# A change to a kernel

A Trainium2 kernel in Tile for eight cores. Each change is traced through the code before it is run; then its result is given, and at the end why.

## The inputs

From the reference program:

~~~python
D_MODEL = 2048
BATCH = 1
SEQ = 256
DEPTH = 1
CTX_LEN = 256
GRID_W = 64
Q_BLOCK = 128
ROPE_THETA = 10000.0
NORM_EPS = 1e-6
MLA_HEADS = 8
MLA_Q_LORA = 768
MLA_KV_LORA = 512
MLA_NOPE = 128
MLA_ROPE = 64
MLA_V = 128
GQA_HEADS = 8
GQA_KV_HEADS = 2
GQA_HEAD_DIM = 128
D_FF = 5632
CONV_W = 3
N_BRANCH = 2
KV_COLS = MLA_KV_LORA + MLA_ROPE + 2 * GQA_KV_HEADS * GQA_HEAD_DIM
Q_COLS = MLA_Q_LORA + GQA_HEADS * GQA_HEAD_DIM
GATE_COLS = N_BRANCH * D_MODEL
IN_COLS = KV_COLS + Q_COLS + GATE_COLS
KV_SPLITS = [MLA_KV_LORA, MLA_KV_LORA + MLA_ROPE, MLA_KV_LORA + MLA_ROPE + GQA_KV_HEADS * GQA_HEAD_DIM]
kernel_name = "hybrid_mla_gqa_convffn_dit_prefix"
_drawn_inputs = setup_float32
def setup_float32(seed: int = 0) -> dict:
    key = jax.random.key(0)
    ks = jax.random.split(key, 24)
    f32 = jnp.float32
    def nrm(k, shape, scale):
        return jax.random.normal(k, shape, f32) * scale
    def gain(k, shape):
        return 1.0 + 0.01 * jax.random.normal(k, shape, f32)
    L, D = DEPTH, D_MODEL
    return {
        "x": nrm(ks[0], (BATCH, SEQ, D), 1.0),
        "c": nrm(ks[1], (BATCH, D), 1.0),
        "ctx": nrm(ks[2], (BATCH, CTX_LEN, D), 1.0),
        "c_ctx": nrm(ks[3], (D,), 0.5),
        "w_ada": nrm(ks[4], (L, D, 6 * D), 0.5 * D ** -0.5),
        "b_ada": nrm(ks[5], (L, 6 * D), 0.01),
        "norm1_g": gain(ks[6], (L, D)),
        "w_in": nrm(ks[7], (L, D, IN_COLS), D ** -0.5),
        "mla_q_norm_g": gain(ks[8], (L, MLA_Q_LORA)),
        "w_q_up": nrm(ks[9], (L, MLA_Q_LORA, MLA_HEADS * (MLA_NOPE + MLA_ROPE)), MLA_Q_LORA ** -0.5),
        "mla_kv_norm_g": gain(ks[10], (L, MLA_KV_LORA)),
        "w_kv_up": nrm(ks[11], (L, MLA_KV_LORA, MLA_HEADS * (MLA_NOPE + MLA_V)), MLA_KV_LORA ** -0.5),
        "gqa_q_norm_g": gain(ks[12], (L, GQA_HEAD_DIM)),
        "gqa_k_norm_g": gain(ks[13], (L, GQA_HEAD_DIM)),
        "w_br_a": nrm(ks[14], (L, MLA_HEADS * MLA_V, D), (MLA_HEADS * MLA_V) ** -0.5),
        "w_br_b": nrm(ks[15], (L, GQA_HEADS * GQA_HEAD_DIM, D), (GQA_HEADS * GQA_HEAD_DIM) ** -0.5),
        "w_out": nrm(ks[16], (L, D, D), D ** -0.5),
        "norm2_g": gain(ks[17], (L, D)),
        "w_up": nrm(ks[18], (L, D, 2 * D_FF), D ** -0.5),
        "conv_w": nrm(ks[19], (L, CONV_W, 2 * D_FF), CONV_W ** -0.5),
        "conv_b": nrm(ks[20], (L, 2 * D_FF), 0.01),
        "w_down": nrm(ks[21], (L, D_FF, D), D_FF ** -0.5),
        "final_norm_g": gain(ks[22], (D,)),
    }
def setup_float32(seed=0):
    import zlib
    import numpy as np
    out = dict(_drawn_inputs(seed))
    spreads = {}
    factors = {'ctx': 4.397,
     'c_ctx': 3.467,
     'b_ada': 6.384,
     'norm1_g': 8.0,
     'mla_q_norm_g': 8.0,
     'w_q_up': 4.285,
     'mla_kv_norm_g': 8.0,
     'gqa_q_norm_g': 8.0,
     'gqa_k_norm_g': 8.0,
     'norm2_g': 8.0,
     'conv_b': 8.0,
     'final_norm_g': 5.664}
    for name, (base, spread) in spreads.items():
        noise = np.random.default_rng([zlib.crc32(name.encode()), seed]).standard_normal(out[name].shape)
        drawn = base * np.exp(spread * noise) if base else spread * noise
        out[name] = __import__('jax').numpy.asarray(drawn.astype(out[name].dtype))
    for name, factor in factors.items():
        out[name] = (out[name] * factor).astype(out[name].dtype)
    return out
def setup_inputs():
    return {k: jnp.asarray(v).astype(jnp.bfloat16) for k, v in setup_float32(0).items()}
~~~

## The kernel

This version passes the check below.

~~~python
import numpy as np
import ml_dtypes
import concourse.bass as bass
import concourse.tile as tile
from concourse import mybir
F32 = mybir.dt.float32
BF = mybir.dt.bfloat16
H = mybir.dt.float16
I32 = mybir.dt.int32
ACT = mybir.ActivationFunctionType
ALU = mybir.AluOpType
AX = mybir.AxisListType
P = 128
EPS = 1e-6
RG = [list(range(8))]
def input_shard_spec():
    m = ("core_a", "core_b", "hbm")
    return {
        "ctx": (None, m, None),
        "c": (None, m),
        "c_ctx": (m,),
        "w_ada": (None, m, None),
        "w_q_up": (None, None, m),
        "w_kv_up": (None, None, m),
        "w_br_a": (None, None, m),
        "w_br_b": (None, None, m),
        "w_out": (None, None, m),
        "w_down": (None, m, None),
        "final_norm_g": (m,),
    }
def _tables():
    t = np.arange(256)
    row, col = (t // 64).astype(np.float32), (t % 64).astype(np.float32)
    def cs(rot):
        half = rot // 2
        inv = np.float32(10000.0) ** (-np.arange(0, half, 2, dtype=np.float32) / np.float32(half))
        q = rot // 4
        C = np.zeros((rot, 256), np.float32)
        S = np.zeros((rot, 256), np.float32)
        R = np.zeros((rot, rot), np.float32)
        for a in range(2):
            ang = (row if a == 0 else col)[None, :] * inv[:, None]
            for pr in range(2):
                sl = slice(a * 2 * q + pr * q, a * 2 * q + pr * q + q)
                C[sl] = np.cos(ang)
                S[sl] = np.sin(ang)
            for i in range(q):
                R[a * 2 * q + i, a * 2 * q + q + i] = -1.0
                R[a * 2 * q + q + i, a * 2 * q + i] = 1.0
        return C, S, R
    Ca, Sa, Ra = cs(64)
    Cb, Sb, Rb = cs(128)
    I = np.eye(128, dtype=np.float32)
    one = np.ones((128, 128), np.float32)
    dup = np.zeros((128, 128), np.float32)
    dup[:64, :64] = np.eye(64)
    dup[:64, 64:] = np.eye(64)
    rotk = np.zeros((128, 128), np.float32)
    rotk[:64, :64] = Ra.T
    rotk[:64, 64:] = Ra.T
    blk = np.kron(np.eye(32, dtype=np.float32), np.ones((4, 4), np.float32))
    c1 = np.concatenate([I, one, blk], 1)
    c2 = np.concatenate([Rb.T, Cb, Sb, dup, rotk, np.concatenate([Ca, Sa], 0), np.concatenate([Ca, Ca], 0),
                         np.concatenate([Sa, Sa], 0)], 1)
    return c1.astype(np.float16), c2.astype(np.float16)
def kernel(tc, ins, outs):
    nc = tc.nc
    out = outs[0]
    c1np, c2np = _tables()
    c1d = nc.inline_tensor(c1np, name="const_a")
    c2d = nc.inline_tensor(c2np, name="const_b")
    sy, ve, sc, pe, gp = nc.sync, nc.vector, nc.scalar, nc.tensor, nc.gpsimd
    r_sc = sc.partition_id()
    r_pe = pe.partition_id()
    r_ve = ve.partition_id()
    r_gp = gp.partition_id()
    from contextlib import ExitStack
    with ExitStack() as es:
        es.enter_context(tc.manual_schedule(engines={mybir.EngineType.SP, mybir.EngineType.PE, mybir.EngineType.Activation}))
        sb = es.enter_context(tc.tile_pool(name="sb", bufs=1))
        ps = es.enter_context(tc.tile_pool(name="ps", bufs=1, space=bass.MemoryType.PSUM))
        wk = es.enter_context(tc.tile_pool(name="wk", bufs=2))
        def T(shape, dt, name, tag=None):
            return sb.tile(shape, dt, name=name, tag=tag or name)
        def mm_bank(name="mmb"):
            return ps.tile([P, 512], F32, name=name, tag="mm", bufs=6)
        def tr_bank(dt, n, name="trb"):
            return ps.tile([P, n], dt, name=name, tag="tr", bufs=2)
        G1 = T([P, 8224], H, "G1")
        G2 = T([P, 6240], H, "G2")
        G3 = T([P, 4160], H, "G3")
        g_ada1 = T([P, 8, 64], F32, "g_ada1")
        g_ada2 = T([P, 512], F32, "g_ada2")
        def blk(G, lo, n):
            return G[:, lo:lo + 8 * n].rearrange("p (r f) -> p r f", r=8)
        g_xn = [blk(G1, 4096 * i, 512) for i in range(2)]
        g_y = [blk(G1, 2048 * i, 256) for i in range(2)]
        g_f = [blk(G1, 4096 + 2064 * i, 258) for i in range(2)]
        g_u = blk(G2, 0, 520)
        g_c = blk(G2, 4160, 260)
        g_m = [blk(G2, 2048 * i, 256) for i in range(2)]
        g_o = [blk(G3, 2048 * i, 256) for i in range(2)]
        g_x1 = [blk(G3, 2080 * i, 260) for i in range(2)]
        g_a2, g_a5, g_ag = blk(g_ada2, 0, 16), blk(g_ada2, 128, 32), blk(g_ada2, 384, 16)
        def dep(ins_, after):
            for a in after:
                tc.add_manual_dep(ins_.ins, a.ins.name, mybir.DependencyInfo(mybir.DependencyClass.Sync, mybir.DependencyReason.DATA),
                                  reason="queue order")
        held = {"ctl": []}
        def load(dst, src, after=(), eng=None):
            i = (eng or sy).dma_start(out=dst, in_=src)
            dep(i, list(after))
            return i
        c1 = T([P, 384], H, "c1")
        xr = T([P, 2, 512], BF, "xr")
        load(xr[:, 0, :], ins["x"][0, bass.ds(r_sc * 32, 32), :].rearrange("t (q f) -> (t q) f", q=4), eng=sc)
        sc.preload_act_table_set("natural_log_exp_and_others")
        load(c1[:], c1d[:])
        load(xr[:, 1, :], ins["ctx"][0].rearrange("t (q f) -> (t q) f", q=4))
        cc_ = T([P, 2, 2], BF, "cc")
        load(cc_[:, 0, :], ins["c"][0].rearrange("(p j) -> p j", j=2))
        load(cc_[:, 1, :], ins["c_ctx"][:].rearrange("(p j) -> p j", j=2))
        wada_d = ins["w_ada"][0].rearrange("(p j) c -> p j c", j=2)
        adaw = []
        for ch in range(6):
            adaw.append(T([P, 2, 2048], BF, "adaw%d" % ch, tag=["A1", "A0", "A2", "A3", "big5", "wu0"][ch]) if ch < 2 else None)
        def load_ada(ch, after=()):
            if ch >= 2:
                adaw[ch] = T([P, 2, 2048], BF, "adaw%d" % ch, tag=["A1", "A0", "A2", "A3", "big5", "wu0"][ch])
            return load(adaw[ch][:], wada_d[:, :, ch * 2048:(ch + 1) * 2048], after)
        load_ada(1)
        load_ada(0)
        ident, ones = c1[:, 0:128], c1[:, 128:256]
        idb = T([P, P], BF, "idb")
        id32 = T([P, P], F32, "id32")
        blk32 = T([P, P], F32, "blk32")
        ve.tensor_copy(blk32[:], c1[:, 256:384])
        ve.tensor_copy(idb[:], ident)
        ve.tensor_copy(id32[:], ident)
        v1 = T([112, P], BF, "v1")
        load(v1[0:96, :], ins["b_ada"][0].rearrange("(b p) -> b p", p=P))
        load(v1[96:112, :], ins["norm1_g"][0].rearrange("(b p) -> b p", p=P))
        v2 = T([17, P], BF, "v2")
        ve.memset(v2[:], 1.0)
        r0 = 0
        voff = {}
        for n, k in (("mla_kv_norm_g", 4), ("gqa_k_norm_g", 1), ("gqa_k_norm_g", 1), (None, 2),
                     ("mla_q_norm_g", 6), (None, 2), ("gqa_q_norm_g", 1)):
            if n is not None:
                load(v2[r0:r0 + k, :], ins[n][0].rearrange("(b p) -> b p", p=P))
                voff.setdefault(n, (0, r0))
            r0 += k
        assert r0 == 17
        r_sp = sy.partition_id()
        win = ins["w_in"][0].rearrange("(j p) c -> p j c", p=P)
        wu = [T([P, 16, 256], BF, "wu0"), T([P, 16, 128], BF, "wu2"), T([P, 16, 128], BF, "wu3")]
        uc = bass.ds((r_sp // 2) * 256 + (r_sp // 4) * 64, 256)
        load(wu[0][:, 0:8], win[:, 0:8, uc])
        es.enter_context(nc.allow_low_precision(reason="fp16 activations"))
        cm = tc.collective(replica_groups=RG, sems=18, shared_outs=[G1[:], G2[:], G3[:], g_ada1[:], g_ada2[:]])
        cc = es.enter_context(cm)
        sems = list(cc.sems)
        def gather(dst, src, i, a2a=False):
            kw = dict(rearrange="R p S f -> S p R f") if a2a else dict(repeat="R p f -> S p R f")
            if src.dtype == H:
                src, d32 = src.bitcast(F32), dst.bitcast(F32)
            else:
                d32 = dst
            inc = cc.remote_dma_broadcast_einops(d32, src, remote_sem=sems[i], **kw)
            cc.wait_inc(sems[i], inc, acquire=[dst])
        epst = T([P, 3], F32, "epst")
        for i, f in enumerate((1.0, 128.0, 192.0)):
            ve.memset(epst[:, i:i + 1], EPS * f)
        def rsqrt(dst, src, scale, kind=0):
            f = (1.0, 128.0, 192.0)[kind]
            sc.activation(dst, src, ACT.Ln, bias=epst[:, kind:kind + 1], scale=scale * f)
            sc.activation(dst, dst, ACT.Exp, scale=-0.5)
        def warm(n, rhs=None):
            pw = ps.tile([P, 512], F32, name="pw", tag="tr", bufs=2)
            for _ in range(n):
                pe.matmul(pw[:, 0:256], ident, c1[:, 0:256] if rhs is None else rhs, start=True, stop=True)
        ss = T([P, 2], F32, "ss")
        dg = T([P, 2, 128], H, "dg")
        xnt = T([P, 1024], H, "xnt", tag="rbc")
        rs = T([P, 2], F32, "rs")
        px = []
        ce = T([P, 4], F32, "ce")
        ccf = cc_[:].rearrange("p v j -> p (v j)")
        sc.activation(ce[:], ccf, ACT.Exp, scale=-1.0)
        for v in (0, 1):
            sq = wk.tile([P, 512], H, name="sqx", tag="pp")
            sc.activation(sq[:], xr[:, v, :], ACT.Square, accum_out=ss[:, v:v + 1])
        pss_ = tr_bank(F32, 512, "pss_")
        pe.matmul(pss_[:, 0:2], blk32[:], ss[:], start=True, stop=True)
        rsqrt(rs[:], pss_[:, 0:2], 1.0 / 2048)
        for v in range(2):
            ve.tensor_scalar_mul(dg[:, v, :], ident, rs[:, v:v + 1])
        for v in range(2):
            pxv = mm_bank("pxv")
            for b in range(4):
                pe.matmul(pxv[:, b * 128:(b + 1) * 128], xr[:, v, b * 128:(b + 1) * 128], dg[:, v, :], start=True, stop=True)
            px.append(pxv)
        for h in range(2):
            for v in range(2):
                o = xnt[:, h * 512:(h + 1) * 512].rearrange("p (q b v t) -> p v q b t", q=2, b=4, v=2)[:, v]
                i = px[v][:].rearrange("p (b t q) -> p q b t", b=4, q=4)[:, 2 * h:2 * h + 2]
                for q in range(2):
                    if v == 0:
                        ve.tensor_copy(o[:, q], i[:, q])
                    else:
                        sc.activation(o[:, q], i[:, q], ACT.Copy)
            if h == 0:
                gather(g_xn[0], xnt[:, 0:512], 0)
        ve.tensor_scalar_add(ce[:], ce[:], 1.0)
        ve.reciprocal(ce[:], ce[:])
        sct = T([P, 2, 4], BF, "sct")
        cf = T([P, 2, 2], F32, "cf")
        ve.tensor_tensor(cf[:], cc_[:], ce[:].rearrange("p (v j) -> p v j", v=2), ALU.mult)
        ve.tensor_copy(sct[:, :, 0:2].rearrange("p j v -> p v j"), cf[:])
        ve.tensor_tensor(sct[:, :, 2:4].rearrange("p j v -> p v j"), cf[:], sct[:, :, 0:2].rearrange("p j v -> p v j"), ALU.subtract)
        pa = mm_bank("pa")
        for ch in (1, 0):
            for b in range(16):
                o = pa[:, (ch * 16 + b) * 4:(ch * 16 + b) * 4 + 4]
                for jj in range(2):
                    pe.matmul(o, adaw[ch][:, jj, b * 128:(b + 1) * 128], sct[:, jj, :], start=jj == 0, stop=jj == 1)
        ada1 = T([P, 64], F32, "ada1")
        pav = pa[:, 0:128].rearrange("p (b e v) -> p b e v", e=2, v=2)
        ve.tensor_copy(ada1[:].rearrange("p (b v) -> p b v", v=2), pav[:, :, 0])
        ve.tensor_tensor(ada1[:].rearrange("p (b v) -> p b v", v=2), ada1[:].rearrange("p (b v) -> p b v", v=2), pav[:, :, 1], ALU.add)
        gather(g_ada1[:], ada1[:], 2)
        gather(g_xn[1], xnt[:, 512:1024], 1)
        v1t = T([P, 112], F32, "v1t")
        pv = tr_bank(BF, 1024, "pv")
        pe.transpose(pv[:, 0:112], v1[:], idb[0:112, 0:112])
        ve.tensor_copy(v1t[:], pv[:, 0:112])
        v2t = T([P, 17], F32, "v2t")
        pv = tr_bank(BF, 1024, "pv2")
        pe.transpose(pv[:, 0:17], v2[:], idb[0:17, 0:17])
        ve.tensor_copy(v2t[:], pv[:, 0:17])
        vt = [v2t, None]
        def vcol(n, i=0, k=1):
            w, o = voff[n]
            return vt[w][:, o + i:o + i + k]
        s1 = T([P, 64], F32, "s1")
        got1 = ve.tensor_reduce(s1[:], g_ada1[:].rearrange("p r c -> p c r"), AX.X, ALU.add)
        load(wu[0][:, 8:16], win[:, 8:16, uc], after=[got1])
        load(wu[1][:], win[:, :, bass.ds((1 - r_sp // 6) * (r_sp * 128 + 576) + 512, 128)], after=[got1])
        c2 = T([P, 640], H, "c2")
        load(c2[:], c2d[:, 0:640])
        rotg, gC, gS = c2[:, 0:128], c2[:, 128:384], c2[:, 384:640]
        load(wu[2][:], win[:, :, bass.ds(r_sp * 128 + 1856, 128)])
        warm(22)
        vl = T([63, P], BF, "vl")
        ve.memset(vl[:], 0.0)
        a0 = r_sp * 704
        for k in range(4):
            voff["cv%d" % k] = (1, 11 * k)
        for r0, c0, n, w in ((0, 0, 5, 128), (6, 5632, 5, 128), (5, 640, 1, 64), (5, 5632 + 640, 1, 64)):
            p0 = 64 if c0 == 5632 + 640 else 0
            load(vl[33 + r0:33 + r0 + n, p0:p0 + w], ins["conv_b"][0][bass.ds(a0 + c0, n * w)].rearrange("(b p) -> b p", p=w))
            for k in range(3):
                load(vl[11 * k + r0:11 * k + r0 + n, p0:p0 + w], ins["conv_w"][0, k][bass.ds(a0 + c0, n * w)].rearrange("(b p) -> b p", p=w))
        load(vl[45:61, :], ins["norm2_g"][0].rearrange("(b p) -> b p", p=P))
        load(vl[61:63, :], ins["final_norm_g"][:].rearrange("(b p) -> b p", p=P))
        voff["norm2_g"], voff["fg"] = (1, 45), (1, 61)
        am = T([P, 2, 32], F32, "am")
        s1v = s1[:].rearrange("p (b v) -> p v b", v=2)
        for v in range(2):
            ve.tensor_tensor(am[:, v, 16:32], s1v[:, v, 0:16], v1t[:, 0:16], ALU.add)
            ve.tensor_tensor(am[:, v, 0:16], s1v[:, v, 16:32], v1t[:, 16:32], ALU.add)
            ve.scalar_tensor_tensor(am[:, v, 0:16], am[:, v, 0:16], 1.0, v1t[:, 96:112], ALU.add, ALU.mult)
        z = T([P, 16, 512], H, "z")
        for j in range(16):
            gx = g_xn[j // 8].rearrange("p r (j v t) -> p j v r t", j=8, v=2)[:, j % 8]
            for v in (0, 1):
                o = z[:, j, 0:256] if v == 1 else z[:, j, 256:512]
                o = o.rearrange("p (r t) -> p r t", r=8)
                if v == 1 and j in (4, 7, 10, 13):
                    gp.tensor_scalar(o, gx[:, v], am[:, v, j:j + 1], am[:, v, 16 + j:17 + j], ALU.mult, ALU.add)
                elif v == 0 or j in (2, 14):
                    ve.tensor_scalar(o, gx[:, v], am[:, v, j:j + 1], am[:, v, 16 + j:17 + j], ALU.mult, ALU.add)
                else:
                    sc.activation(o, gx[:, v], ACT.Identity, bias=am[:, v, 16 + j:17 + j], scale=am[:, v, j:j + 1])
        half = pe.snap((r_pe % 2) * 256)
        lat6 = pe.snap(256 - (r_pe // 6) * (1 - r_pe // 7) * 256)
        def stats(pstile, dstbuf):
            sq = wk.tile([P, 256], H, name="sq", tag="sq")
            sc.activation(sq[:], pstile[:, 0:256], ACT.Square)
            pt = tr_bank(F32, 512, "pst")
            for t in range(2):
                pe.matmul(pt[:, t:t + 1], sq[:, t * 128:(t + 1) * 128], ones[:, 0:1], start=True, stop=True)
            return ve.tensor_copy(dstbuf, pt[:, 0:2])
        ug = T([P, 3], F32, "ug")
        ve.tensor_copy(ug[:, 0:2], v2t[:, bass.ds(ve.snap((r_ve // 2) * 2 + voff["mla_kv_norm_g"][1]), 2)])
        ve.tensor_copy(ug[:, 2:3], v2t[:, bass.ds(ve.snap(r_ve + voff["mla_q_norm_g"][1]), 1)])
        su = T([P, 520], H, "su01")
        pus = [mm_bank("pu") for _ in range(2)]
        for j in range(16):
            for i in range(2):
                pe.matmul(pus[i][:, 0:256], wu[0][:, j, i * 128:(i + 1) * 128], z[:, j, bass.ds(half, 256)], start=j == 0, stop=j == 15)
        pc = mm_bank("pc")
        for j in range(16):
            if j == 6:
                for i in range(2):
                    done_u = ve.tensor_scalar_mul(su[:, i * 256:(i + 1) * 256], pus[i][:, 0:256], ug[:, i:i + 1])
                    stats(pus[i], su[:, 512 + 4 * i:516 + 4 * i].bitcast(F32))
                gather(g_u, su[:], 3)
            pe.matmul(pc[:, 0:256], wu[1][:, j, :], z[:, j, bass.ds(lat6, 256)], start=j == 0, stop=j == 15)
        pq = mm_bank("pq")
        for j in range(16):
            pe.matmul(pq[:, 0:256], wu[2][:, j, :], z[:, j, 256:512], start=j == 0, stop=j == 15)
        suc = T([P, 260], H, "suc")
        done_c = ve.tensor_scalar_mul(suc[:, 0:256], pc[:, 0:256], ug[:, 2:3])
        stats(pc, suc[:, 256:260].bitcast(F32))
        gather(g_c, suc[:], 4)
        wkv = T([P, 4, 256], BF, "wkv")
        load(wkv[:], ins["w_kv_up"][0].rearrange("(j p) c -> p j c", p=P), after=[done_c])
        wq = T([P, 6, 192], BF, "wq")
        prev = [load(wq[:], ins["w_q_up"][0].rearrange("(j p) c -> p j c", p=P))]
        c3 = T([P, 1024], H, "c3")
        load(c3[:], c2d[:, 640:1664])
        dupk, rotk = c3[0:64, 0:128], c3[0:64, 128:256]
        tq, kC, kS = [c3[:, 256 + 256 * i:512 + 256 * i] for i in range(3)]
        wg = [None, None]
        for b in (1, 0):
            wg[b] = T([P, 16, 256], BF, "wg%d" % b)
            prev.append(load(wg[b][:], win[:, :, bass.ds(r_sp * 256 + 2880 + 2048 * b, 256)], after=prev[-1:] if b else prev[-2:-1]))
        wbr = [None, None]
        for b, n in ((1, "w_br_b"), (0, "w_br_a")):
            wbr[b] = T([P, 8, 256], BF, "wbr%d" % b)
            prev.append(load(wbr[b][:], ins[n][0].rearrange("(j p) c -> p j c", p=P), after=prev[-2:-1]))
        wo = T([P, 16, 256], BF, "wo", tag="wu0")
        load_wo = (load(wo[:], ins["w_out"][0].rearrange("(j p) c -> p j c", p=P), ))
        prev.append(load_wo)
        xd = T([P, 2, 256], BF, "xd")
        load(xd[:], ins["x"][0].rearrange("(t p) d -> p t d", p=P)[:, :, bass.ds(r_sp * 256, 256)])
        prev.append(load_ada(2, after=prev[-2:-1]))
        prev.append(load_ada(3, after=prev[-2:-1]))
        load4 = load_ada(4)
        prev.append(load4)
        vlt = T([P, 63], F32, "vlt")
        vt[1] = vlt
        qbs = T([P, 2], F32, "qbs")
        stats(pq, qbs[:])
        qg = T([P, 256], H, "qg")
        ve.tensor_scalar_mul(qg[:], pq[:, 0:256], vcol("gqa_q_norm_g"))
        rsqrt(qbs[:], qbs[:], 1.0 / 128, 1)
        pr = mm_bank("pr")
        pe.matmul(pr[:, 0:256], rotg, qg[:], start=True, stop=True)
        qbr = T([P, 256], H, "qbr")
        tmp = wk.tile([P, 256], F32, name="ropet", tag="f32t", bufs=4)
        ve.tensor_tensor(tmp[:], pr[:, 0:256], gS, ALU.mult)
        ve.tensor_tensor(qbr[:], qg[:], gC, ALU.mult)
        ve.tensor_tensor(qbr[:], qbr[:], tmp[:], ALU.add)
        warm(10)
        def bcast_rows(col, n, name):
            pb = mm_bank(name)
            for t in range(n):
                pe.matmul(pb[:, t * 128:(t + 1) * 128], col[:, t:t + 1].to_broadcast([P, P]), id32[:], start=True, stop=True)
            return pb
        def bcast_sums(col, name):
            hl = T([P, 2, 4], BF, "hl" + name)
            ve.tensor_copy(hl[:, 0], col[:])
            ve.tensor_tensor(hl[:, 1], col[:], hl[:, 0], ALU.subtract)
            def mm():
                pb = mm_bank(name)
                for t in range(4):
                    for e in range(2):
                        pe.matmul(pb[:, t * 128:(t + 1) * 128], hl[:, e, t:t + 1].to_broadcast([P, P]), idb[:], start=e == 0, stop=e == 1)
                return pb
            return mm
        so = T([P, 2, 256], H, "so")
        kvh = ve.snap((r_ve // 4) * 256)
        kvs = ve.snap((r_ve // 4) * 4 + 512)
        kvg = gp.snap((r_gp // 4) * 256)
        kvp = pe.snap((r_pe // 4) * 256)
        gst = g_u[:, :, 512:520].bitcast(F32)
        es2 = ExitStack()
        es2.enter_context(tc.manual_schedule(engines={mybir.EngineType.DVE}))
        rk = T([P, 4], F32, "rk")
        ve.tensor_copy(rk[:].rearrange("p (h t) -> p h t", h=2), g_u[:, 4:6, bass.ds(kvs, 4)].bitcast(F32))
        bg = bcast_sums(rk, "pbg")
        rkv = T([P, 4], F32, "rkv")
        t8 = T([P, 2, 4], F32, "t8")
        ve.tensor_tensor(t8[:], gst[:, 0:2], gst[:, 2:4], ALU.add)
        ve.tensor_tensor(rkv[:].rearrange("p (h t) -> p h t", h=2), t8[:, :, 0:2], t8[:, :, 2:4], ALU.add)
        vraw = T([P, 2, 256], H, "vraw")
        gp.tensor_copy(vraw[:], g_u[:, 6:8, bass.ds(kvg, 256)])
        prg = mm_bank("prg")
        pe.matmul(prg[:, 0:256], rotg, g_u[:, 5, bass.ds(kvp, 256)], start=True, stop=True)
        bk = bcast_sums(rkv, "pbk")
        pbg = bg()
        pbk = bk()
        rkb = T([P, 512], F32, "rkb")
        rsqrt(rkb[:], pbg[:], 1.0 / 128)
        rkvb = T([P, 512], F32, "rkvb", tag="rbc")
        rsqrt(rkvb[:], pbk[:], 1.0 / 512)
        kg = T([P, 256], H, "kg")
        t1 = wk.tile([P, 256], F32, name="ropet", tag="f32t", bufs=4)
        t2 = wk.tile([P, 256], F32, name="ropeu", tag="f32u")
        ve.tensor_tensor(t2[:], g_u[:, 5, bass.ds(kvh, 256)], gC, ALU.mult)
        ve.tensor_tensor(t1[:], prg[:, 0:256], gS, ALU.mult)
        ve.tensor_tensor(kg[:], t1[:], t2[:], ALU.add)
        def ckv(i, h=None):
            s = g_u[:, 2 * (i // 2):2 * (i // 2) + 2, (i % 2) * 256:(i % 2) * 256 + 256]
            return s if h is None else s[:, h]
        sb_ = []
        for qt in range(2):
            pss = mm_bank("pssb")
            q_ = qbr[:, qt * 128:(qt + 1) * 128]
            pe.matmul(pss[:, 0:256], q_, g_u[:, 4, bass.ds(kvp, 256)], start=True, stop=True)
            pe.matmul(pss[:, 256:512], q_, kg[:], start=True, stop=True)
            sb_.append(pss)
        pk = mm_bank("pk")
        for i in range(4):
            pe.matmul(pk[:].rearrange("p (h t) -> p h t", h=2), wkv[:, i, 0:128], ckv(i), start=i == 0, stop=i == 3)
        def row_max(pss, rscale, qt, nm, cols=None):
            mx = wk.tile([P, 1], F32, name="mx", tag="mx" + nm)
            if cols is None:
                ve.tensor_reduce(mx[:], pss[:], AX.X, ALU.max)
            else:
                ve.tensor_tensor_reduce(pss[:], pss[:], cols, 1.0, -3.0e38, ALU.mult, ALU.max, mx[:])
            ve.scalar_tensor_tensor(mx[:], mx[:], -1.0, rscale[:, qt:qt + 1], ALU.mult, ALU.mult)
            return mx
        def expo(pss, rscale, qt, nm, mx):
            pp = wk.tile([P, 512], H, name="pp", tag="pp" if nm == "a" else "ppb")
            sm = wk.tile([P, 1], F32, name="sm", tag="sm" + nm)
            sc.activation(pp[:], pss[:], ACT.Exp, bias=mx[:], scale=rscale[:, qt:qt + 1], accum_out=sm[:])
            return pp, sm
        def inv(sm, nm):
            ve.reciprocal(sm[:], sm[:])
            di = wk.tile([P, 128], H, name="di", tag="di" + nm)
            ve.tensor_scalar_mul(di[:], ident, sm[:])
            return di
        def turn(pT, pp, di, qt, on_act):
            pt = mm_bank("ppt")
            for kt in range(4):
                pe.matmul(pt[:, kt * 128:(kt + 1) * 128], pp[:, kt * 128:(kt + 1) * 128], di[:], start=True, stop=True)
            o, i = pT[:, :, qt * 128:(qt + 1) * 128], pt[:].rearrange("p (k q) -> p k q", k=4)
            if on_act:
                sc.activation(o, i, ACT.Copy)
            else:
                ve.tensor_copy(o, i)
        def av(vtl, pT, osl):
            po = mm_bank("po")
            for kt in range(4):
                pe.matmul(po[:, 0:256], vtl[:, kt, :], pT[:, kt, :], start=kt == 0, stop=kt == 3)
            return ve.tensor_copy(osl, po[:, 0:256])
        mxb = [row_max(sb_[qt], qbs, qt, "b", rkb[:]) for qt in range(2)]
        eb = [expo(sb_[qt], qbs, qt, "b", mxb[qt]) for qt in range(2)]
        kn = T([P, 512], H, "kn")
        ve.tensor_tensor(kn[:], pk[:], rkvb[:], ALU.mult)
        dib = [inv(eb[qt][1], "b") for qt in range(2)]
        pvt = tr_bank(H, 1024, "pvt")
        for t in range(4):
            pe.transpose(pvt[:, t * 128:(t + 1) * 128], vraw[:, t // 2, (t % 2) * 128:(t % 2) * 128 + 128], ident)
        vb = T([P, 4, 128], H, "vb")
        sc.activation(vb[:], pvt[:, 0:512].rearrange("p (k q) -> p k q", k=4), ACT.Copy)
        rq = T([P, 2], F32, "rq")
        ve.tensor_reduce(rq[:], g_c[:, 0:6, 256:260].bitcast(F32).rearrange("p i t -> p t i"), AX.X, ALU.add)
        rsqrt(rq[:], rq[:], 1.0 / 768, 2)
        pd = mm_bank("pd")
        pe.matmul(pd[:].rearrange("p (h t) -> p h t", h=2), dupk, g_c[0:64, 6:8, 0:256], start=True, stop=True)
        prk = mm_bank("prk")
        pe.matmul(prk[:, 0:256], rotk, g_c[0:64, 7, 0:256], start=True, stop=True)
        wqr = T([P, 6, 128], BF, "wqr")
        gp.tensor_copy(wqr[:, :, 0:64], wq[:, :, 128:192])
        for a in range(2):
            gp.tensor_scalar_mul(wqr[:, :, 64 + a * 32:80 + a * 32], wq[:, :, 128 + a * 32 + 16:128 + a * 32 + 32], -1.0)
            gp.tensor_copy(wqr[:, :, 80 + a * 32:96 + a * 32], wq[:, :, 128 + a * 32:128 + a * 32 + 16])
        pqn = mm_bank("pqn")
        for i in range(6):
            pe.matmul(pqn[:, 0:256], wq[:, i, 0:128], g_c[:, i, 0:256], start=i == 0, stop=i == 5)
        pqr = mm_bank("pqr")
        for i in range(6):
            pe.matmul(pqr[:, 0:256], wqr[:, i, :], g_c[:, i, 0:256], start=i == 0, stop=i == 5)
        t1 = wk.tile([P, 256], F32, name="ropet", tag="f32t", bufs=4)
        t2 = wk.tile([P, 256], F32, name="ropeu", tag="f32u")
        kp = T([P, 512], H, "kp")
        ve.tensor_tensor(t2[:], pd[:, 256:512], kC, ALU.mult)
        ve.tensor_tensor(t1[:], prk[:, 0:256], kS, ALU.mult)
        ve.tensor_tensor(kp[:, 256:512], t1[:], t2[:], ALU.add)
        sc.activation(kp[:, 0:256], pd[:, 0:256], ACT.Copy)
        qn = T([P, 256], H, "qn")
        sc.activation(qn[:], pqn[:, 0:256], ACT.Copy)
        qp = T([P, 256], H, "qp")
        ve.tensor_tensor(qp[:], pqr[:, 0:256], tq, ALU.mult)
        pTb = T([P, 4, 256], H, "pTb")
        for qt in range(2):
            turn(pTb, eb[qt][0], dib[qt], qt, True)
        rsqrt(rkv[:], rkv[:], 1.0 / 512)
        sa_ = []
        for qt in range(2):
            pss = mm_bank("pssa")
            for n, (qq, kk) in enumerate(((qn, kn), (qp, kp))):
                pe.matmul(pss[:], qq[:, qt * 128:(qt + 1) * 128], kk[:], start=n == 0, stop=n == 1)
            sa_.append(pss)
        av(vb, pTb, so[:, 1, :])
        gather(g_o[1], so[:, 1, :], 5)
        pvv = mm_bank("pvv")
        for t in range(4):
            for i in range(4):
                pe.matmul(pvv[:, t * 128:(t + 1) * 128], ckv(i, t // 2)[:, (t % 2) * 128:(t % 2) * 128 + 128], wkv[:, i, 128:256], start=i == 0, stop=i == 3)
        mxa = [row_max(sa_[qt], rq, qt, "a") for qt in range(2)]
        ea = [expo(sa_[qt], rq, qt, "a", mxa[qt]) for qt in range(2)]
        dia = [inv(ea[qt][1], "a") for qt in range(2)]
        va = T([P, 4, 128], H, "va")
        ve.tensor_tensor(va[:], pvv[:].rearrange("p (t d) -> p t d", t=4), rkv[:].unsqueeze(2).to_broadcast([P, 4, 128]), ALU.mult)
        gates = T([P, 2, 2, 256], H, "gates")
        pgs = {}
        def gate_mm(b, m):
            pg = mm_bank("pg")
            for j in range(16):
                pe.matmul(pg[:, 0:256], wg[b][:, j, m * 128:(m + 1) * 128], z[:, j, 256:512], start=j == 0, stop=j == 15)
            pgs[b, m] = pg
        def gate_act(b, m):
            return sc.activation(gates[:, b, m, :], pgs[b, m][:, 0:256], ACT.Tanh, scale=0.5)
        pTa = T([P, 4, 256], H, "pTa")
        turn(pTa, ea[0][0], dia[0], 0, True)
        turn(pTa, ea[1][0], dia[1], 1, True)
        av(va, pTa, so[:, 0, :])
        gather(g_o[0], so[:, 0, :], 6)
        es2.close()
        gate_mm(1, 0)
        sc.preload_act_table_set("exp_and_others")
        hold_o = gate_act(1, 0)
        dep(load_wo, [hold_o])
        gate_mm(1, 1)
        gate_act(1, 1)
        sm_ = T([P, 2, 256], H, "smrg")
        tbs = []
        def br(b, m):
            pb = mm_bank("pbr")
            for h in range(8):
                pe.matmul(pb[:, 0:256], wbr[b][:, h, m * 128:(m + 1) * 128], g_o[b][:, h, :], start=h == 0, stop=h == 7)
            return pb
        for m in range(2):
            pb = br(1, m)
            tb = wk.tile([P, 256], F32, name="tb", tag="f32u")
            ve.scalar_tensor_tensor(tb[:], gates[:, 1, m, :], 1.0, pb[:, 0:256], ALU.add, ALU.mult)
            tbs.append(tb)
        for m in range(2):
            gate_mm(0, m)
            gate_act(0, m)
        sc.preload_act_table_set("natural_log_exp_and_others")
        done_m = []
        for m in range(2):
            pb = br(0, m)
            ta = wk.tile([P, 256], F32, name="ta", tag="f32t", bufs=4)
            ve.scalar_tensor_tensor(ta[:], gates[:, 0, m, :], 1.0, pb[:, 0:256], ALU.add, ALU.mult)
            done_m.append(ve.tensor_tensor(sm_[:, m, :], ta[:], tbs[m][:], ALU.add))
            gather(g_m[m], sm_[:, m, :], 9 + m)
        dep(load4, done_m[1:])
        late = T([P, 4096], F32, "late", tag="z")
        xT = late[:, 3072:3584].rearrange("p (m t) -> p m t", m=2)
        pxt = tr_bank(BF, 1024, "pxt")
        for m in range(2):
            for t in range(2):
                pe.transpose(pxt[:, m * 256 + t * 128:m * 256 + t * 128 + 128], xd[:, t, m * 128:(m + 1) * 128], idb[:])
        ve.tensor_copy(xT, pxt[:, 0:512].rearrange("p (m t) -> p m t", m=2))
        ada2 = T([P, 64], F32, "ada2")
        def ada_chunk(ch):
            pa2 = tr_bank(F32, 512, "pa2")
            for b in range(16):
                for jj in range(2):
                    pe.matmul(pa2[:, b:b + 1], adaw[ch][:, jj, b * 128:(b + 1) * 128], sct[:, jj, 0:1], start=jj == 0, stop=jj == 1)
            return ve.tensor_copy(ada2[:, (ch - 2) * 16:(ch - 1) * 16], pa2[:, 0:16])
        m2 = T([P, 64], F32, "m2")
        a2 = T([P, 16], F32, "a2")
        sh2 = m2[:, 16:32]
        g12 = T([P, 2, 2], F32, "g12")
        r2 = ve.snap(r_ve * 2)
        def ada_sum(lo, hi, g):
            ve.tensor_reduce(m2[:, lo:hi], g.rearrange("p r c -> p c r"), AX.X, ALU.add)
            ve.tensor_tensor(m2[:, lo:hi], m2[:, lo:hi], v1t[:, 32 + lo:32 + hi], ALU.add)
        ada_chunk(2)
        gather(g_a2, ada2[:, 0:16], 7)
        ada_chunk(3)
        ada_sum(0, 16, g_a2)
        ve.tensor_scalar_mul(g12[:, 0, :], m2[:, 0:16][:, bass.ds(r2, 2)], 0.5)
        wup = []
        wupd = ins["w_up"][0].rearrange("(j p) c -> p j c", p=P)
        def load_up(q, after):
            t = T([P, 4, 1408], BF, "wup%d" % q, tag="A%d" % q)
            js = slice(4 * q, 4 * q + 4)
            l1 = load(t[:, :, 0:704], wupd[:, js, bass.ds(r_sp * 704, 704)], after=after)
            load(t[:, :, 704:768], wupd[:, js, bass.ds(r_sp * 704 + 5632 + 640, 64)])
            l2 = load(t[:, :, 768:1408], wupd[:, js, bass.ds(r_sp * 704 + 5632, 640)])
            wup.append(t)
            return l1, l2
        l1, _ = load_up(0, prev[-1:])
        l1, l2 = load_up(1, [l1, done_m[1]])
        ada_chunk(4)
        warm(12)
        x1 = late[:, 2560:3072].rearrange("p (m t) -> p m t", m=2)
        sx = T([P, 2, 260], H, "sx1")
        sqx = []
        for m in range(2):
            po = mm_bank("pwo")
            for jj in range(2):
                for R in range(8):
                    pe.matmul(po[:, 0:256], wo[:, 2 * R + jj, m * 128:(m + 1) * 128], g_m[jj][:, R, :],
                              start=R + jj == 0, stop=R == 7 and jj == 1)
            done_x = ve.scalar_tensor_tensor(x1[:, m, :], po[:, 0:256], g12[:, 0, m:m + 1], xT[:, m, :], ALU.mult, ALU.add)
            sq = wk.tile([P, 256], H, name="sq", tag="sq")
            sc.activation(sq[:], x1[:, m, :], ACT.Square)
            ve.tensor_copy(sx[:, m, 0:256], x1[:, m, :])
            sqx.append(sq)
            if m == 0:
                continue
            for n in range(2):
                pt = tr_bank(F32, 512, "pts")
                for t in range(2):
                    pe.matmul(pt[:, t:t + 1], sqx[n][:, t * 128:(t + 1) * 128], ones[:, 0:1], start=True, stop=True)
                ve.tensor_copy(sx[:, n, 256:260].bitcast(F32), pt[:, 0:2])
                gather(g_x1[n], sx[:, n, :], 11 + n)
        gather(g_a5, ada2[:, 16:48], 8)
        ada_sum(16, 48, g_a5)
        load_up(2, [l1, done_x])
        _, l2 = load_up(3, [l2])
        load_ada(5)
        wdn = []
        wd01 = T([P, 2, 2048], BF, "wdn01", tag="wu0")
        wdt = [wd01[:, 0], wd01[:, 1]] + [T([P, 2048], BF, "wdn%d" % k, tag=["wu2", "wu3", "wbr0", "wbr1"][k - 2])[:] for k in range(2, 6)]
        for k in (2, 3, 4, 5, 0, 1):
            n = 128 if k < 5 else 64
            load(wdt[k][0:n, :], ins["w_down"][0, k * 128:k * 128 + n, :])
        pv = tr_bank(BF, 1024, "pvl")
        pe.transpose(pv[:, 0:63], vl[:], idb[0:63, 0:63])
        ve.tensor_copy(vlt[:], pv[:, 0:63])
        ve.scalar_tensor_tensor(a2[:], m2[:, 32:48], 1.0, vcol("norm2_g", 0, 16), ALU.add, ALU.mult)
        x1n = late[:, 1536:2048].rearrange("p (t d) -> p t d", t=2)
        pxn = mm_bank("pxn")
        for t in range(2):
            for m in range(2):
                pe.transpose(pxn[:, t * 256 + m * 128:t * 256 + m * 128 + 128], x1[:, m, t * 128:(t + 1) * 128], id32[:])
        sc.activation(x1n, pxn[:].rearrange("p (t d) -> p t d", t=2), ACT.Copy)
        pfg = bcast_rows(vcol("fg", 0, 2), 2, "pfg")
        fgb = late[:, 2048:2304]
        sc.activation(fgb, pfg[:, 0:256], ACT.Copy)
        r2p = T([P, 2, 2], F32, "r2p")
        r2n = T([P, 2], F32, "r2n")
        for m in range(2):
            ve.tensor_reduce(r2p[:, m, :], g_x1[m][:, :, 256:260].bitcast(F32).rearrange("p i t -> p t i"), AX.X, ALU.add)
        ve.tensor_tensor(r2n[:], r2p[:, 0, :], r2p[:, 1, :], ALU.add)
        rsqrt(r2n[:], r2n[:], 1.0 / 2048)
        warm(20)
        pb2 = bcast_rows(r2n, 2, "pb2")
        r2b = T([P, 256], F32, "r2b")
        ve.tensor_copy(r2b[:], pb2[:, 0:256])
        z2 = T([P, 16, 256], H, "z2", tag="wg0")
        warm(6)
        for j in range(16):
            zt = wk.tile([P, 256], F32, name="zt", tag="f32t", bufs=4)
            ve.scalar_tensor_tensor(zt[:], g_x1[j % 2][:, j // 2, 0:256], a2[:, j:j + 1], r2b[:], ALU.mult, ALU.mult)
            sc.activation(z2[:, j, :], zt[:], ACT.Identity, bias=sh2[:, j:j + 1])
        hT = T([P, 6, 256], H, "hT")
        abuf = {}
        def conv_a(m, pu):
            t1 = wk.tile([P, 256], F32, name="cv", tag="f32t", bufs=4)
            o = t1[:]
            c = [vcol("cv%d" % k, m) for k in range(4)]
            sc.activation(o, pu[:, 0:256], ACT.Identity, bias=c[3], scale=c[1])
            ve.scalar_tensor_tensor(o[:, 1:256], pu[:, 0:255], c[0], o[:, 1:256], ALU.mult, ALU.add)
            ve.scalar_tensor_tensor(o[:, 0:255], pu[:, 1:256], c[2], o[:, 0:255], ALU.mult, ALU.add)
            return o
        def conv_b(m, o):
            if m <= 5:
                a = late[:, m * 256:m * 256 + 256]
                n = 128 if m < 5 else 64
                sc.activation(a[0:n, :], o[0:n, :], ACT.Tanh, scale=0.5)
                ve.scalar_tensor_tensor(a[0:n, :], a[0:n, :], 1.0, o[0:n, :], ALU.add, ALU.mult)
                abuf[m] = a
                if m == 5:
                    b = wk.tile([64, 256], F32, name="cvb", tag="cvb", bufs=1)
                    sc.activation(b[:], o[64:128, :], ACT.Copy)
                    ve.tensor_tensor(hT[0:64, 5, :], a[0:64, :], b[:], ALU.mult)
            else:
                ve.tensor_tensor(hT[:, m - 6, :], abuf[m - 6], o, ALU.mult)
        sc.preload_act_table_set("exp_and_others")
        banks = {m: mm_bank("pup") for m in range(6)}
        for j in range(16):
            for m in range(6):
                pe.matmul(banks[m][:, 0:256], wup[j // 4][:, j % 4, m * 128:(m + 1) * 128], z2[:, j, :], start=j == 0, stop=j == 15)
        ada_chunk(5)
        gather(g_ag, ada2[:, 48:64], 17)
        for m in range(6, 11):
            banks[m] = tr_bank(F32, 512, "pup6") if m == 6 else mm_bank("pup")
            for j in range(16):
                pe.matmul(banks[m][:, 0:256], wup[j // 4][:, j % 4, m * 128:(m + 1) * 128], z2[:, j, :], start=j == 0, stop=j == 15)
        prev_o = None
        for m in range(11):
            o = conv_a(m, banks[m])
            if m > 0:
                conv_b(m - 1, prev_o)
            prev_o = o
        conv_b(10, prev_o)
        syb = T([P, 2, 8, 256], H, "syb", tag="big5")
        ofb = T([P, 2, 2048], BF, "ofb", tag="wg1")
        ks = (0, 1, 2, 3, 5, 4)
        def down(py, k, c, tt):
            n = 128 if k < 5 else 64
            pe.matmul(py[:], hT[0:n, k, tt * 128:(tt + 1) * 128], wdt[k][0:n, c * 512:(c + 1) * 512], start=k == ks[0], stop=k == ks[-1])
        def evac(py, c, tt):
            dst = syb[:, tt, 2 * c:2 * c + 2, :].rearrange("p s f -> p (s f)")
            if c == 3 and tt == 1:
                sc.activation(dst[:, 0:256], py[:, 0:256], ACT.Copy)
                ve.tensor_copy(dst[:, 256:512], py[:, 256:512])
            elif c % 2:
                ve.tensor_copy(dst, py[:])
            else:
                sc.activation(dst, py[:], ACT.Copy)
        py = [mm_bank("py") for c in range(4)]
        for k in ks:
            for c in range(4):
                down(py[c], k, c, 0)
        for c in range(4):
            evac(py[c], c, 0)
        gather(g_y[0], syb[:, 0], 13, a2a=True)
        sc.preload_act_table_set("natural_log_exp_and_others")
        for c in range(4):
            py = mm_bank("py")
            for k in ks:
                down(py, k, c, 1)
            evac(py, c, 1)
        ada_sum(48, 64, g_ag)
        ve.tensor_scalar_mul(g12[:, 1, :], m2[:, 48:64][:, bass.ds(r2, 2)], 0.5)
        pg2 = bcast_rows(g12[:, 1, :], 2, "pg2")
        g2b = late[:, 2304:2560]
        sc.activation(g2b, pg2[:, 0:256], ACT.Copy)
        gather(g_y[1], syb[:, 1], 14, a2a=True)
        sf = T([P, 2, 258], H, "sf")
        x2 = late[:, 3584:4096].rearrange("p (t d) -> p t d", t=2)
        for tt in range(2):
            pz = mm_bank("pz")
            for R in range(8):
                pe.matmul(pz[:, 0:256], ident, g_y[tt][:, R, :], start=R == 0, stop=R == 7)
            ve.tensor_tensor(x2[:, tt, :], pz[:, 0:256], g2b, ALU.mult)
            ve.tensor_tensor(x2[:, tt, :], x2[:, tt, :], x1n[:, tt, :], ALU.add)
            sq = wk.tile([P, 256], H, name="sq", tag="sq")
            sc.activation(sq[:], x2[:, tt, :], ACT.Square, accum_out=sf[:, tt, 256:258].bitcast(F32))
            ve.tensor_tensor(sf[:, tt, 0:256], x2[:, tt, :], fgb, ALU.mult)
            gather(g_f[tt], sf[:, tt, :], 15 + tt)
        for tt in range(2):
            rf = wk.tile([P, 1], F32, name="rf", tag="rf")
            ve.tensor_reduce(rf[:], g_f[tt][:, :, 256:258].bitcast(F32).rearrange("p i t -> p t i"), AX.X, ALU.add)
            rsqrt(rf[:], rf[:], 1.0 / 2048)
            of = ofb[:, tt].rearrange("p (r d) -> p r d", r=8)
            ve.tensor_scalar_mul(of, g_f[tt][:, :, 0:256], rf[:])
            sy.dma_start(out=out[0, tt * 128:(tt + 1) * 128, :], in_=ofb[:, tt])
~~~

## The check

Each version is built for the chip and then run in the instruction-level simulator with its race detector on. The run must end, and the outputs must be finite and agree with the reference within bounds. A version can fail by a data race, a semaphore race, a deadlock, NaN or inf, wrong values, a read of memory that it has not written, or a refusal by the build. The simulator fills memory that was never written with NaN and refuses most reads of bytes that still belong to an earlier tile. Tile gives a tile its slot at its first write; tiles of one tag take their slots in the order in which the code first writes them, while other ready work may be reordered; a deadlock over slots is found when the kernel is built.

## Change 1, to the kernel above

~~~diff
--- before.py
+++ after.py
@@ -251,19 +251,6 @@
         rotg, gC, gS = c2[:, 0:128], c2[:, 128:384], c2[:, 384:640]
         load(wu[2][:], win[:, :, bass.ds(r_sp * 128 + 1856, 128)])
         warm(22)
-        vl = T([63, P], BF, "vl")
-        ve.memset(vl[:], 0.0)
-        a0 = r_sp * 704
-        for k in range(4):
-            voff["cv%d" % k] = (1, 11 * k)
-        for r0, c0, n, w in ((0, 0, 5, 128), (6, 5632, 5, 128), (5, 640, 1, 64), (5, 5632 + 640, 1, 64)):
-            p0 = 64 if c0 == 5632 + 640 else 0
-            load(vl[33 + r0:33 + r0 + n, p0:p0 + w], ins["conv_b"][0][bass.ds(a0 + c0, n * w)].rearrange("(b p) -> b p", p=w))
-            for k in range(3):
-                load(vl[11 * k + r0:11 * k + r0 + n, p0:p0 + w], ins["conv_w"][0, k][bass.ds(a0 + c0, n * w)].rearrange("(b p) -> b p", p=w))
-        load(vl[45:61, :], ins["norm2_g"][0].rearrange("(b p) -> b p", p=P))
-        load(vl[61:63, :], ins["final_norm_g"][:].rearrange("(b p) -> b p", p=P))
-        voff["norm2_g"], voff["fg"] = (1, 45), (1, 61)
         am = T([P, 2, 32], F32, "am")
         s1v = s1[:].rearrange("p (b v) -> p v b", v=2)
         for v in range(2):
@@ -303,8 +290,8 @@
         for j in range(16):
             if j == 6:
                 for i in range(2):
-                    done_u = ve.tensor_scalar_mul(su[:, i * 256:(i + 1) * 256], pus[i][:, 0:256], ug[:, i:i + 1])
-                    stats(pus[i], su[:, 512 + 4 * i:516 + 4 * i].bitcast(F32))
+                    ve.tensor_scalar_mul(su[:, i * 256:(i + 1) * 256], pus[i][:, 0:256], ug[:, i:i + 1])
+                    done_u = stats(pus[i], su[:, 512 + 4 * i:516 + 4 * i].bitcast(F32))
                 gather(g_u, su[:], 3)
             pe.matmul(pc[:, 0:256], wu[1][:, j, :], z[:, j, bass.ds(lat6, 256)], start=j == 0, stop=j == 15)
         pq = mm_bank("pq")
@@ -315,7 +302,7 @@
         stats(pc, suc[:, 256:260].bitcast(F32))
         gather(g_c, suc[:], 4)
         wkv = T([P, 4, 256], BF, "wkv")
-        load(wkv[:], ins["w_kv_up"][0].rearrange("(j p) c -> p j c", p=P), after=[done_c])
+        load(wkv[:], ins["w_kv_up"][0].rearrange("(j p) c -> p j c", p=P), after=[done_u])
         wq = T([P, 6, 192], BF, "wq")
         prev = [load(wq[:], ins["w_q_up"][0].rearrange("(j p) c -> p j c", p=P))]
         c3 = T([P, 1024], H, "c3")
@@ -326,6 +313,25 @@
         for b in (1, 0):
             wg[b] = T([P, 16, 256], BF, "wg%d" % b)
             prev.append(load(wg[b][:], win[:, :, bass.ds(r_sp * 256 + 2880 + 2048 * b, 256)], after=prev[-1:] if b else prev[-2:-1]))
+        vl = T([63, P], BF, "vl")
+        ve.memset(vl[:], 0.0)
+        a0 = r_sp * 704
+        for m0, r0, c0, n, w in ((0, 0, 0, 5, 128), (6, 18, 5632, 5, 128), (5, 15, 640, 1, 64), (5, 15, 5632 + 640, 1, 64)):
+            p0 = 64 if c0 == 5632 + 640 else 0
+            load(vl[r0:r0 + 3 * n, p0:p0 + w].rearrange("(k b) p -> k b p", k=3),
+                 ins["conv_w"][0][:, bass.ds(a0 + c0, n * w)].rearrange("k (b p) -> k b p", p=w))
+            load(vl[33 + m0:33 + m0 + n, p0:p0 + w], ins["conv_b"][0][bass.ds(a0 + c0, n * w)].rearrange("(b p) -> b p", p=w))
+        load(vl[45:61, :], ins["norm2_g"][0].rearrange("(b p) -> b p", p=P))
+        load(vl[61:63, :], ins["final_norm_g"][:].rearrange("(b p) -> b p", p=P))
+        voff["norm2_g"], voff["fg"] = (1, 45), (1, 61)
+        def tap(k, m):
+            if k == 3:
+                c = 33 + m
+            elif m < 5:
+                c = 5 * k + m
+            else:
+                c = 15 + k if m == 5 else 12 + 5 * k + m
+            return vlt[:, c:c + 1]
         wbr = [None, None]
         for b, n in ((1, "w_br_b"), (0, "w_br_a")):
             wbr[b] = T([P, 8, 256], BF, "wbr%d" % b)
@@ -519,13 +525,13 @@
         pTa = T([P, 4, 256], H, "pTa")
         turn(pTa, ea[0][0], dia[0], 0, True)
         turn(pTa, ea[1][0], dia[1], 1, True)
-        av(va, pTa, so[:, 0, :])
+        done_o = av(va, pTa, so[:, 0, :])
         gather(g_o[0], so[:, 0, :], 6)
         es2.close()
         gate_mm(1, 0)
         sc.preload_act_table_set("exp_and_others")
-        hold_o = gate_act(1, 0)
-        dep(load_wo, [hold_o])
+        gate_act(1, 0)
+        dep(load_wo, [done_o])
         gate_mm(1, 1)
         gate_act(1, 1)
         sm_ = T([P, 2, 256], H, "smrg")
@@ -660,7 +666,7 @@
         def conv_a(m, pu):
             t1 = wk.tile([P, 256], F32, name="cv", tag="f32t", bufs=4)
             o = t1[:]
-            c = [vcol("cv%d" % k, m) for k in range(4)]
+            c = [tap(k, m) for k in range(4)]
             sc.activation(o, pu[:, 0:256], ACT.Identity, bias=c[3], scale=c[1])
             ve.scalar_tensor_tensor(o[:, 1:256], pu[:, 0:255], c[0], o[:, 1:256], ALU.mult, ALU.add)
             ve.scalar_tensor_tensor(o[:, 0:255], pu[:, 1:256], c[2], o[:, 0:255], ALU.mult, ALU.add)
~~~

### Trace

1. The hunks in order.
   - Hunk 1 removes the early `vl` block: the tile, its memset, 16 conv loads, 2 gain loads and the `voff["cv%d"]` entries.
   - Hunk 2 moves `done_u` from the scaling multiply to the value returned by `stats`.
   - Hunk 3 makes the `wkv` load wait on `done_u` in place of `done_c`.
   - Hunk 4 puts a `vl` block after the `wg` loads. It has 4 merged `conv_w` loads, 4 `conv_b` loads, 2 gain loads, a new row layout and `tap(k, m)`.
   - Hunk 5 replaces `hold_o` (an ACT tanh) by `done_o` (the DVE copy in `av`) as what `load_wo` waits for.
   - Hunk 6 makes `conv_a` read `tap(k, m)`.
   - Pools, PSUM tags, shapes and the `sems` indices stay as they were. `vl` is still [63, 128] BF under its own tag.

2. Removed names. `a0` is used only in the `vl` block and is set again before its loads. `voff["cv%d"]` had one reader, `conv_a`, which now calls `tap`. `voff["norm2_g"]` and `voff["fg"]` are set in hunk 4; their readers are `vcol("norm2_g", 0, 16)` and `vcol("fg", 0, 2)`, far below. `tap` closes over `vlt`, assigned by `vlt = T([P, 63], F32, "vlt")` before the first `conv_a`. No name is missing.

3. Is `done_u` an instruction handle? `stats` ends with `return ve.tensor_copy(dstbuf, pt[:, 0:2])`, so it is. After i = 0 and i = 1 it names the second copy into `su[:, 516:520]`. That copy needs the PE stats matmuls at j == 6, which need `wu[0]`, `z` and the ACT square. The SP queue has already issued `wu[0]`, `wu[1]`, `c2` and `wu[2]`. Nothing the copy needs lies behind `wkv` on SP, so the wait can be met. `wkv` has its own tag and one first write, so loading it earlier overwrites nothing live.

4. The `prev` slices. After `wq`, `prev=[wq]`. For b=1, `prev[-1:]` is [wq]; for b=0, `prev[-2:-1]` is [wq]. The new loads are not appended, so `wbr[1]` waits on `prev[-2:-1]` = [wg1] and `wbr[0]` on [wg0]. `load_ada(2)` gets [wbr0] and `load_ada(3)` gets [load_wo]. In `load_wo = (load(..., ))` the comma is inside the call, so `load_wo` is an instruction and not a tuple. The edges are as before.

5. Can SP stall on `ve.memset(vl[:], 0.0)`? The loads write the same bytes after it, which Tile orders, so SP waits there on DVE. The memset has no input. DVE work written before it (`done_c`, the `pc` stats) needs PE work fed by loads already ahead on SP. The manual DVE section opens only later, at `es2`, and the memset precedes it. No cycle closes here.

6. Does `load_wo` waiting on `done_o` make a cycle? SP is in program order, so `xd`, `adaw2`, `adaw3` and `adaw4` sit behind `load_wo`. `done_o` is `ve.tensor_copy(osl, po[:, 0:256])`, reached through `va`, `pTa`, `kn`, `qn` and `kp`. Their loads are `wkv`, `wq` and `c3`, all ahead of `load_wo`. The gathers that feed them, `g_u` and `g_c`, come from `su` and `suc`, also independent of later SP loads. `xd` is first read at `pxt`, after `es2.close()`, and `adaw2` in `ada_chunk(2)`, later still on PE. `wo` is first read in `pwo`. Neither PE nor the manual DVE order needs a later SP load before `done_o`.

7. Is `wo`'s slot safe? It takes tag `wu0`, last read by the `pus` matmuls. Tile's release of `wu[0]` orders that, and the manual edge only delays the load further. Dropping `hold_o` removes no protection of bytes.

8. Layout by hand.
   - First trip: r0=0, n=5, rows 0..14, row 5k+b. `tap(0,0)`=0, `tap(2,4)`=14.
   - Second: r0=18, source column 5632, rows 18..32, row 18+5k+b. For m=6+b, `12 + 5*k + m` = 18+5k+b. `tap(2,10)` = 32.
   - Third and fourth: r0=15, n=1, rows 15..17, columns 0:64 and then 64:128. `tap(k,5)` = 15+k.
   - Bias rows are 33+m0+b: 33..37, 39..43 and 38 in two halves; `tap(3,m)` = 33+m.
   - Gain rows stay at 45..60 and 61..62. Row 44 keeps the memset's zero, as before.

   The coefficients match the old ones.

9. Source bounds. `ins["conv_w"][0][:, bass.ds(a0 + c0, n * w)]` is [3, 640], viewed as k, b, p = [3, 5, 128] with steps 11264, 128, 1. The largest start is 7·704+5632 = 10560; 10560+640 = 11200, within 11264. The n=1 case starts at most at 10560+640 = 11200 and ends at 11264. Nothing runs outside.

10. The new destination is `vl[r0:r0 + 3 * n, p0:p0 + w].rearrange("(k b) p -> k b p", k=3)`. For n=1 the b dimension has size 1, so partitions come from k alone. For n=5 the dims are [5 rows, 3], [1 row, 5], [1, 128]. Does the second dim step whole partitions? As written, yes. The Trainium skill's DMA page warns that an SBUF-side pattern whose non-leading dim steps whole partitions builds and runs but mis-addresses on the chip, with later steps staying in the partition's row. Taken literally, partitions 0, 5 and 10 would get 640 elements each, against a row of 128.

11. Does that settle the n=5 loads? The two dims are exactly mergeable: 5 steps of one row make the outer step, so the view equals 15 consecutive partitions by 128 elements. The old layout, with taps 11 rows apart, could not be merged that way; the new numbering makes it possible. If the builder folds adjacent dims, or the simulator indexes flat by partition and element, the bytes land as step 8 computes. If it takes partitions from dim 0 only, 1024 bytes per partition run past the `vl` row, and rows such as 1..4 keep the memset's zeros. The printed lines do not show which. This is the one open risk.

12. Reads of `vl`. `pe.transpose(pv[:, 0:63], vl[:], idb[0:63, 0:63])` comes long after, and Tile orders it behind the memset and the ten loads. The memset covers all 63 rows, so no byte of `vl` is unwritten. `conv_a` uses [P, 1] fp32 columns of `vlt`, legal as bias, scale and scalar operands as before.

13. Weighing. Every dependency edge is satisfiable (steps 3 to 6), slots are safe (step 7), and row numbers and bounds agree (steps 8 and 9). The riskiest new access is the three-dim `vl` destination. Its dims describe one contiguous run of partitions, `vl[r0:r0 + 3 * n, ...]`, which favours correct bytes when they are folded or indexed flat. Were it to fail, wrong taps or an access outside the row would show first. The forecast is a pass, held back by that one access.

Verdict before the run: it passes the check (chance of passing: 73 in 100).

### Result

The version read memory that it had not written, or went out of bounds.

~~~text
concourse.bass_interp.WorkerFailure: Worker process crashed during simulation: 1 (exit code 1), 2 (exit code 1), 3 (exit code 1), 4 (exit code 1), 5 (exit code 1), 6 (exit code 1), 7 (exit code 1), 8 (exit code 1)
Worker 1 raised ValueError: vl_461: access pattern [[640, 3], [1, 640]] at element offset 0, with 2-byte elements, spans bytes [0, 1280) of each partition, counted from the tensor's first byte there, but the tensor's bytes there are [0, 256). On trn2 a run past the end does not wrap into the next partition: it lands on whatever is allocated after the tensor in the same one. Keep the access inside the tensor, or allocate one tensor that covers the whole range
(The other workers' errors are in this exception's `raised`, and on stderr.)
~~~

## Trying a fix

Steps 10 and 11 named this fault as the open risk, and the forecast was still a pass. The message's `[[640, 3], [1, 640]]` at offset 0 is the first trip's destination, with n=5: only three partitions stay in dim 0, and 640 elements of 2 bytes give 1280, against the row's 256. A repair must give each n=5 load its rows in dim 0.

~~~diff
--- before.py
+++ after.py
@@ -319,6 +319,10 @@
         for m0, r0, c0, n, w in ((0, 0, 0, 5, 128), (6, 18, 5632, 5, 128), (5, 15, 640, 1, 64), (5, 15, 5632 + 640, 1, 64)):
             p0 = 64 if c0 == 5632 + 640 else 0
-            load(vl[r0:r0 + 3 * n, p0:p0 + w].rearrange("(k b) p -> k b p", k=3),
-                 ins["conv_w"][0][:, bass.ds(a0 + c0, n * w)].rearrange("k (b p) -> k b p", p=w))
+            if n == 1:
+                load(vl[r0:r0 + 3, p0:p0 + w], ins["conv_w"][0][:, bass.ds(a0 + c0, w)])
+            else:
+                for k in range(3):
+                    load(vl[r0 + n * k:r0 + n * k + n, p0:p0 + w],
+                         ins["conv_w"][0, k][bass.ds(a0 + c0, n * w)].rearrange("(b p) -> b p", p=w))
             load(vl[33 + m0:33 + m0 + n, p0:p0 + w], ins["conv_b"][0][bass.ds(a0 + c0, n * w)].rearrange("(b p) -> b p", p=w))
         load(vl[45:61, :], ins["norm2_g"][0].rearrange("(b p) -> b p", p=P))
~~~

Each n=5 load now names five rows in dim 0 and 128 elements within a row, so none runs past 256 bytes. The n=1 loads keep all three taps merged as a two-dim copy. Rows still match `tap`, and the block has 14 loads in place of the original 18. No new tile or semaphore slot appears. The remaining risk is a fault in the moved waits that the crash hid, but those waits look satisfiable, so a pass is likely. Chance of passing: 87 in 100.

The patched version passed the check.

The run confirms that loads with their rows in dim 0 stay inside `vl`, and that the moved waits pass together with them; no run tested one of those waits alone, and the patched version was not run on a chip. The patch cures the fault. It gives up the merging of taps for n=5: the block has 14 loads, against 10 in the change and 18 before it. Both n=5 trips are mended, and the n=1 loads stay merged.

## Why change 1 failed

The DMA takes partitions from dim 0 of an SBUF-side pattern, and later steps stay inside that partition's row. The rule stands in the message and in the Trainium skill's DMA page. The five rows of `b` and the 128 columns are one run in flat order, but not within a partition.

Before the change, each tap had its own load, whose rows were dim 0.

A chip would be harmed too: by that page the bytes land in whatever follows the tensor in the partition, and most intended rows stay unloaded (not run).

The trace in hindsight. Step 11 went wrong. Step 10 had the right arithmetic: "640 elements each, against a row of 128", with the skill's warning beside it. Step 11 then called the case open because "The two dims are exactly mergeable", holding possible, without support, that k and b would fold into 15 partitions. Its "If the builder folds adjacent dims, or the simulator indexes flat by partition and element, the bytes land as step 8 computes" was false for folding: the fold that the message shows joined b with p, since 5 rows of 128 are also contiguous in flat order. The pattern as written has a second dim that steps whole rows, so the DMA rule spoke against it, and nothing printed showed a fold that would save it. Step 13 repeated the error by letting "one contiguous run of partitions" outweigh the rule.

Step 8's tap rows for n=5 held in the failing version only if k and b folded into partitions; the patched version reaches those same rows with one load per tap. Step 13's "row numbers and bounds agree (steps 8 and 9)" was false for the destination, since step 9 checked the source alone. Step 11's "1024 bytes per partition run past the `vl` row" is correct. In step 12, "no byte of `vl` is unwritten" is true because of the memset, but was not the danger. Steps 3 to 7, on the waits and slots, agree with the patched version's pass.

To carry over. When a change merges DMAs by a `rearrange` that splits the partition axis of an SBUF operand, take partitions from dim 0 only and compare the bytes of the remaining dims with the tensor's row. Contiguous row numbers do not excuse a second dim with a count above 1 that steps whole rows.
